# Deepening the attention software pipeline: later copy, value, output and mix stages on PE, ScalarE and VectorE

A Trainium2 kernel in raw Bass, reviewed for correctness before it was run.

## The reference

~~~python
import math
import jax, jax.numpy as jnp
from jax import lax
import numpy as np
D_MODEL = 1024
BATCH = 1
SEQ = 512
DEPTH = 2
DEC_BATCH = 1
DEC_SEQ = 64
PAST_LEN = 256
CHUNK = 64
HEAD_DIM = 64
H_A = 4
KV_A = 2
G_A = H_A // KV_A
WINDOW_A = 128
PREV_A = WINDOW_A // CHUNK
H_B = 4
D_B = HEAD_DIM
H_C = 4
PREV_C = 8
WINDOW_C = PREV_C * CHUNK
C_REL_CLIP = 128
T5_BUCKETS = 32
T5_MAX_DIST = 128
T5_HEADS = H_A + H_B
Q_A = H_A * HEAD_DIM
KVW_A = KV_A * HEAD_DIM
W_B = H_B * 2 * D_B
W_C = H_C * HEAD_DIM
IN_COLS = Q_A + 2 * KVW_A + 3 * W_B + 3 * W_C
MIX_WIDTH = H_A * HEAD_DIM + W_B + W_C
D_FF = -(-8 * D_MODEL // (3 * 256)) * 256
QBLOCK = 128
NEG_INF = -1e30
kernel_name = "hybrid_chunk_streaming_encoder_step"
def rmsnorm(x, g, eps=1e-6):
    xf = x.astype(jnp.float32)
    y = xf * lax.rsqrt(jnp.mean(xf * xf, axis=-1, keepdims=True) + eps)
    return (y * g.astype(jnp.float32)).astype(x.dtype)
def swiglu(h, w_gate, w_up, w_down):
    return (jax.nn.silu(h @ w_gate) * (h @ w_up)) @ w_down
def t5_bucket(rel):
    half = T5_BUCKETS // 2
    max_exact = half // 2
    base = jnp.where(rel > 0, half, 0)
    n = jnp.abs(rel)
    nf = jnp.maximum(n, 1).astype(jnp.float32)
    large = max_exact + (jnp.log(nf / max_exact) / math.log(T5_MAX_DIST / max_exact)
                         * (half - max_exact)).astype(jnp.int32)
    large = jnp.minimum(large, half - 1)
    return base + jnp.where(n < max_exact, n, large)
def t5_bias(table, h0, h1, qpos, kpos):
    b = table[:, h0:h1][t5_bucket(kpos[None, :] - qpos[:, None])]
    return jnp.transpose(b, (2, 0, 1)).astype(jnp.float32)
def clipped_rel_bias(table, qpos, kpos):
    idx = jnp.clip(qpos[:, None] - kpos[None, :], -C_REL_CLIP, C_REL_CLIP) + C_REL_CLIP
    return jnp.transpose(table[idx], (2, 0, 1)).astype(jnp.float32)
def chunk_mask(qpos, kpos, n_prev):
    qc = qpos[:, None] // CHUNK
    kc = kpos[None, :] // CHUNK
    m = (kpos[None, :] >= 0) & (kc <= qc)
    if n_prev is not None:
        m = m & (kc >= qc - n_prev)
    return m
def gqa_attend(q, k, v, bias, mask, sink):
    scale = q.shape[-1] ** -0.5
    s = jnp.einsum('bqhgd,bkhd->bhgqk', q, k).astype(jnp.float32) * scale + bias
    s = jnp.where(mask, s, NEG_INF)
    if sink is None:
        p = jax.nn.softmax(s, axis=-1)
    else:
        sk = sink.astype(jnp.float32)[None, :, :, None, None]
        m = jnp.maximum(jnp.max(s, axis=-1, keepdims=True), sk)
        e = jnp.exp(s - m)
        p = e / (jnp.sum(e, axis=-1, keepdims=True) + jnp.exp(sk - m))
    return jnp.einsum('bhgqk,bkhd->bqhgd', p.astype(v.dtype), v)
def band_prompt(q, k, v, n_prev, bias_fn, sink):
    B, S = q.shape[0], q.shape[1]
    P = n_prev * CHUNK
    kp = jnp.pad(k, ((0, 0), (P, 0), (0, 0), (0, 0)))
    vp = jnp.pad(v, ((0, 0), (P, 0), (0, 0), (0, 0)))
    def one(c):
        s0 = c * CHUNK
        qc = lax.dynamic_slice_in_dim(q, s0, CHUNK, axis=1)
        kc = lax.dynamic_slice_in_dim(kp, s0, P + CHUNK, axis=1)
        vc = lax.dynamic_slice_in_dim(vp, s0, P + CHUNK, axis=1)
        qpos = s0 + jnp.arange(CHUNK)
        kpos = s0 - P + jnp.arange(P + CHUNK)
        return gqa_attend(qc, kc, vc, bias_fn(qpos, kpos), chunk_mask(qpos, kpos, n_prev), sink)
    out = lax.map(one, jnp.arange(S // CHUNK))
    return jnp.moveaxis(out, 0, 1).reshape(B, S, -1)
def band_sample(q, k_new, v_new, k_cache, v_cache, n_prev, bias_fn, sink):
    B, T = q.shape[0], q.shape[1]
    R = k_cache.shape[1]
    kk = jnp.concatenate([k_cache, k_new], axis=1)
    vv = jnp.concatenate([v_cache, v_new], axis=1)
    qpos = PAST_LEN + jnp.arange(T)
    kpos = jnp.concatenate([PAST_LEN - R + jnp.arange(R), PAST_LEN + jnp.arange(T)])
    out = gqa_attend(q, kk, vv, bias_fn(qpos, kpos), chunk_mask(qpos, kpos, n_prev), sink)
    return out.reshape(B, T, -1), kk[:, -R:], vv[:, -R:]
def diff_attend(q, k, v, bias, mask, lam, g, lam_init):
    B, Tq, H = q.shape[0], q.shape[1], q.shape[2]
    Tk = k.shape[1]
    q2 = q.reshape(B, Tq, H, 2, D_B)
    k2 = k.reshape(B, Tk, H, 2, D_B)
    s = jnp.einsum('bqhmd,bkhmd->bhmqk', q2, k2).astype(jnp.float32) * (D_B ** -0.5) + bias[:, None]
    s = jnp.where(mask, s, NEG_INF)
    p = jax.nn.softmax(s, axis=-1)
    a = p[:, :, 0] - lam * p[:, :, 1]
    o = jnp.einsum('bhqk,bkhe->bqhe', a.astype(v.dtype), v)
    return rmsnorm(o, g, 1e-5) * (1.0 - lam_init)
def diff_prompt(q, k, v, bias_fn, lam, g, lam_init):
    B, S = q.shape[0], q.shape[1]
    kpos = jnp.arange(S)
    def one(i):
        s0 = i * QBLOCK
        qb = lax.dynamic_slice_in_dim(q, s0, QBLOCK, axis=1)
        qpos = s0 + jnp.arange(QBLOCK)
        return diff_attend(qb, k, v, bias_fn(qpos, kpos), chunk_mask(qpos, kpos, None), lam, g, lam_init)
    out = lax.map(one, jnp.arange(S // QBLOCK))
    return jnp.moveaxis(out, 0, 1).reshape(B, S, -1)
def split_qkv(proj):
    B, T = proj.shape[0], proj.shape[1]
    sizes = [Q_A, KVW_A, KVW_A, W_B, W_B, W_B, W_C, W_C, W_C]
    offs = np.cumsum(sizes)[:-1].tolist()
    qa, ka, va, qb, kb, vb, qc, kc, vc = jnp.split(proj, offs, axis=-1)
    return (qa.reshape(B, T, KV_A, G_A, HEAD_DIM), ka.reshape(B, T, KV_A, HEAD_DIM),
            va.reshape(B, T, KV_A, HEAD_DIM),
            qb.reshape(B, T, H_B, 2 * D_B), kb.reshape(B, T, H_B, 2 * D_B), vb.reshape(B, T, H_B, 2 * D_B),
            qc.reshape(B, T, H_C, 1, HEAD_DIM), kc.reshape(B, T, H_C, HEAD_DIM), vc.reshape(B, T, H_C, HEAD_DIM))
def setup_inputs(seed: int = 0) -> dict:
    key = jax.random.key(seed)
    ks = jax.random.split(key, 32)
    def nrm(k, shape, s):
        return jax.random.normal(k, shape, jnp.float32) * s
    ra = min(WINDOW_A, PAST_LEN)
    rc = min(WINDOW_C, PAST_LEN)
    return {
        "x_prompt": nrm(ks[0], (BATCH, SEQ, D_MODEL), 1.0),
        "x_sample": nrm(ks[1], (DEC_BATCH, DEC_SEQ, D_MODEL), 1.0),
        "cache_a_k": nrm(ks[2], (DEPTH, DEC_BATCH, ra, KV_A, HEAD_DIM), 1.0),
        "cache_a_v": nrm(ks[3], (DEPTH, DEC_BATCH, ra, KV_A, HEAD_DIM), 1.0),
        "cache_b_k": nrm(ks[4], (DEPTH, DEC_BATCH, PAST_LEN, H_B, 2 * D_B), 1.0),
        "cache_b_v": nrm(ks[5], (DEPTH, DEC_BATCH, PAST_LEN, H_B, 2 * D_B), 1.0),
        "cache_c_k": nrm(ks[6], (DEPTH, DEC_BATCH, rc, H_C, HEAD_DIM), 1.0),
        "cache_c_v": nrm(ks[7], (DEPTH, DEC_BATCH, rc, H_C, HEAD_DIM), 1.0),
        "norm_attn": 1.0 + nrm(ks[8], (DEPTH, D_MODEL), 0.01),
        "w_in": nrm(ks[9], (DEPTH, D_MODEL, IN_COLS), D_MODEL ** -0.5),
        "sinks_a": nrm(ks[10], (DEPTH, H_A), 0.5),
        "lam_q1": nrm(ks[11], (DEPTH, D_B), 0.1),
        "lam_k1": nrm(ks[12], (DEPTH, D_B), 0.1),
        "lam_q2": nrm(ks[13], (DEPTH, D_B), 0.1),
        "lam_k2": nrm(ks[14], (DEPTH, D_B), 0.1),
        "subln_b": 1.0 + nrm(ks[15], (DEPTH, 2 * D_B), 0.01),
        "rel_bias_c": nrm(ks[16], (DEPTH, 2 * C_REL_CLIP + 1, H_C), 0.1),
        "t5_table": nrm(ks[17], (T5_BUCKETS, T5_HEADS), 0.1),
        "w_out": nrm(ks[18], (DEPTH, MIX_WIDTH, D_MODEL), MIX_WIDTH ** -0.5),
        "norm_ffn": 1.0 + nrm(ks[19], (DEPTH, D_MODEL), 0.01),
        "w_gate": nrm(ks[20], (DEPTH, D_MODEL, D_FF), D_MODEL ** -0.5),
        "w_up": nrm(ks[21], (DEPTH, D_MODEL, D_FF), D_MODEL ** -0.5),
        "w_down": nrm(ks[22], (DEPTH, D_FF, D_MODEL), D_FF ** -0.5),
        "norm_final": 1.0 + nrm(ks[23], (D_MODEL,), 0.01),
    }
def reference(x_prompt, x_sample, cache_a_k, cache_a_v, cache_b_k, cache_b_v, cache_c_k, cache_c_v,
              norm_attn, w_in, sinks_a, lam_q1, lam_k1, lam_q2, lam_k2, subln_b, rel_bias_c, t5_table,
              w_out, norm_ffn, w_gate, w_up, w_down, norm_final):
    xp, xs = x_prompt, x_sample
    S = xp.shape[1]
    Bs, T = xs.shape[0], xs.shape[1]
    ra_p = min(WINDOW_A, S)
    rc_p = min(WINDOW_C, S)
    pa_k, pa_v, pb_k, pb_v, pc_k, pc_v = [], [], [], [], [], []
    sa_k, sa_v, sb_k, sb_v, sc_k, sc_v = [], [], [], [], [], []
    for l in range(DEPTH):
        lam_init = 0.8 - 0.6 * math.exp(-0.3 * l)
        lam = (jnp.exp(jnp.sum(lam_q1[l].astype(jnp.float32) * lam_k1[l].astype(jnp.float32)))
               - jnp.exp(jnp.sum(lam_q2[l].astype(jnp.float32) * lam_k2[l].astype(jnp.float32)))
               + lam_init)
        sink = sinks_a[l].reshape(KV_A, G_A)
        rel_c = rel_bias_c[l]
        bias_a = lambda qp, kp: t5_bias(t5_table, 0, H_A, qp, kp).reshape(KV_A, G_A, qp.shape[0], kp.shape[0])
        bias_b = lambda qp, kp: t5_bias(t5_table, H_A, T5_HEADS, qp, kp)
        bias_c = lambda qp, kp: clipped_rel_bias(rel_c, qp, kp)[:, None]
        h = rmsnorm(xp, norm_attn[l])
        qa, ka, va, qb, kb, vb, qc, kc, vc = split_qkv(h @ w_in[l])
        oa = band_prompt(qa, ka, va, PREV_A, bias_a, sink)
        ob = diff_prompt(qb, kb, vb, bias_b, lam, subln_b[l], lam_init)
        oc = band_prompt(qc, kc, vc, PREV_C, bias_c, None)
        xp = xp + jnp.concatenate([oa, ob, oc], axis=-1) @ w_out[l]
        xp = xp + swiglu(rmsnorm(xp, norm_ffn[l]), w_gate[l], w_up[l], w_down[l])
        pa_k.append(ka[:, S - ra_p:]); pa_v.append(va[:, S - ra_p:])
        pb_k.append(kb); pb_v.append(vb)
        pc_k.append(kc[:, S - rc_p:]); pc_v.append(vc[:, S - rc_p:])
        h = rmsnorm(xs, norm_attn[l])
        qa, ka, va, qb, kb, vb, qc, kc, vc = split_qkv(h @ w_in[l])
        oa, na_k, na_v = band_sample(qa, ka, va, cache_a_k[l], cache_a_v[l], PREV_A, bias_a, sink)
        kb_all = jnp.concatenate([cache_b_k[l], kb], axis=1)
        vb_all = jnp.concatenate([cache_b_v[l], vb], axis=1)
        qpos = PAST_LEN + jnp.arange(T)
        kpos = jnp.arange(cache_b_k.shape[2] + T)
        ob = diff_attend(qb, kb_all, vb_all, bias_b(qpos, kpos), chunk_mask(qpos, kpos, None),
                         lam, subln_b[l], lam_init).reshape(Bs, T, -1)
        oc, nc_k, nc_v = band_sample(qc, kc, vc, cache_c_k[l], cache_c_v[l], PREV_C, bias_c, None)
        xs = xs + jnp.concatenate([oa, ob, oc], axis=-1) @ w_out[l]
        xs = xs + swiglu(rmsnorm(xs, norm_ffn[l]), w_gate[l], w_up[l], w_down[l])
        sa_k.append(na_k); sa_v.append(na_v)
        sb_k.append(kb); sb_v.append(vb)
        sc_k.append(nc_k); sc_v.append(nc_v)
    y_prompt = rmsnorm(xp, norm_final)
    y_sample = rmsnorm(xs, norm_final)
    return (y_prompt, y_sample,
            jnp.stack(pa_k), jnp.stack(pa_v), jnp.stack(pb_k), jnp.stack(pb_v), jnp.stack(pc_k), jnp.stack(pc_v),
            jnp.stack(sa_k), jnp.stack(sa_v), jnp.stack(sb_k), jnp.stack(sb_v), jnp.stack(sc_k), jnp.stack(sc_v))
_drawn_inputs = setup_inputs
def setup_inputs(seed=0):
    import zlib
    import numpy as np
    out = dict(_drawn_inputs(seed))
    spreads = {}
    factors = {'norm_attn': 4.429,
     'sinks_a': 64.0,
     'subln_b': 21.597,
     'rel_bias_c': 8.0,
     'norm_ffn': 6.106,
     'norm_final': 195.898,
     'cache_b_k': 8.0,
     'cache_b_v': 8.0}
    for name, (base, spread) in spreads.items():
        noise = np.random.default_rng([zlib.crc32(name.encode()), seed]).standard_normal(out[name].shape)
        drawn = base * np.exp(spread * noise) if base else spread * noise
        out[name] = __import__('jax').numpy.asarray(drawn.astype(out[name].dtype))
    for name, factor in factors.items():
        out[name] = (out[name] * factor).astype(out[name].dtype)
    return out
~~~

## The kernel before

This version passed the check below.

Parts that the change does not touch are left out, as marked.

~~~python
from contextlib import ExitStack
import concourse.bass as bass
from concourse import mybir
F32 = mybir.dt.float32
F32R = mybir.dt.float32r
ALU = mybir.AluOpType
ACT = mybir.ActivationFunctionType
AX_X = mybir.AxisListType.X
P = 128
CHUNK = 64
HD = 64
NEG_INF = -1e30
LAM_INIT = [0.2, 0.8 - 0.6 * 2.718281828459045 ** -0.3]
BACK = 384
WIDE = BACK + P
ROW = WIDE + P
UNIT = 8
class Job:
    def __init__(self, kind, head, block):
        self.kind, self.head, self.block = kind, head, block
        self.sample = block == 4
        self.rows = 64 if self.sample else P
        self.q0 = 4 * P if self.sample else block * P
        self.maps = 2 if kind == "B" else 1
        cached = {"A": 1, "B": 2, "C": 2}[kind]
        if self.sample:
            self.keys = [(True, r, P) for r in range(cached)] + [(False, 4, 64)]
            self.bias0 = 0 if kind == "A" else BACK - cached * P
        elif kind == "A":
            self.keys = [(False, t, P) for t in range(max(block - 1, 0), block + 1)]
            self.bias0 = P * (2 - len(self.keys))
# ... lines 32 to 35 left out
def encoder(nc, ins, outs, bias_rows_dram):
    DEPTH, D, _ = ins["w_in"].shape
    S = ins["x_prompt"].shape[1]
    TS = ins["x_sample"].shape[1]
    T = S + TS
    KD = D // P
    FF = ins["w_gate"].shape[2] // P
    NIN = ins["w_in"].shape[2] // P
    H2 = T // 2
    ST = S // P
    assert (S, TS, KD, NIN, FF) == (512, 64, 8, 22, 22)
    DOWN_SIZES = [8, 8, 6]
    IN0, OUT0 = 0, NIN
    GU0 = OUT0 + KD
    DN0 = GU0 + 2 * FF
    UNITS = DN0 + len(DOWN_SIZES) * KD
    SLOTS = 2
    groups = [(2 + h, [Job("B", h, b) for b in (3, 2, 1, 0, 4)]) for h in range(4)]
    groups += [(6 + i, [Job("C", 2 * i + e, b) for b in (3, 2, 1, 0, 4) for e in range(2)]) for i in range(2)]
    groups += [(i, [Job("A", 2 * i + e, b) for b in (3, 2, 1, 0, 4) for e in range(2)]) for i in range(2)]
    jobs = [j for _, js in groups for j in js]
    NJ = len(jobs)
    tiles = 0
    for n, j in enumerate(jobs):
        j.n, j.s0 = n, tiles
        tiles += j.maps
        j.on_act = n % 2 == 0
    NS = tiles
    for g, (_, js) in enumerate(groups):
        for j in js:
            j.group, j.last = g, j is js[-1]
    for what in (True, False):
        done = 0
        for j in jobs:
            if j.on_act == what:
                done += 2 if j.sample else 1
            if what:
                j.act_copies = done
            else:
                j.dve_copies = done
    ACT_COPIES, DVE_COPIES = jobs[-1].act_copies, jobs[-1].dve_copies
    NG = len(groups)
    TICKS = 7
    ctx = ExitStack()
    with ctx:
        used = []
        def sb_at(name, shape, offset, dt=F32):
            size = 4
            for n in shape[1:]:
                size *= n
            used.append(offset + size)
            return nc.alloc_sbuf_tensor_at(name, shape, dt, offset=BASE + offset)
        BASE = -(-nc.sbuf_base // 64) * 64
        TB = 4 * T
        X0 = 0
        ACT0 = X0 + KD * TB
        XG0 = ACT0 + 2 * FF * TB
        RING0 = XG0 + 2 * KD * TB
        MB0 = RING0 + SLOTS * 3 * UNIT * P * 4
        MA0 = MB0 + 4 * WIDE * 4
        MC0 = MA0 + 4 * 2 * P * 4
        RS0 = MC0 + 4 * WIDE * 4
        AC0 = RS0 + TB
        SM0 = AC0 + 2 * TB
        x = sb_at("x", [P, KD, T], X0)
        ff_hi = sb_at("ff_hi", [P, FF, T], ACT0, F32R)
        ff_lo = sb_at("ff_lo", [P, FF, T], ACT0 + FF * TB, F32R)
        proj = sb_at("proj", [P, NIN, T], ACT0)
        mix_hi = sb_at("mix_hi", [P, KD, T], ACT0 + NIN * TB, F32R)
        mix_lo = sb_at("mix_lo", [P, KD, T], ACT0 + (NIN + KD) * TB, F32R)
        k_rows = sb_at("k_rows", [P, 5, 7 * P], ACT0 + NIN * TB)
        kcT = sb_at("kcT", [P, 13, P], ACT0 + (NIN + 2 * KD) * TB)
        vc = sb_at("vc", [P, 13 * P], ACT0 + (NIN + 2 * KD) * TB + 13 * P * 4)
        x_rows = sb_at("x_rows", [P, 5, D], ACT0)
        TAB0 = ACT0 + NIN * TB
        sel_t5 = sb_at("sel_t5", [32, ROW], TAB0)
        sel_c = sb_at("sel_c", [P, 2, ROW], TAB0 + ROW * 4)
        rows_t5 = sb_at("rows_t5", [8, ROW], TAB0 + 3 * ROW * 4)
        rows_c = sb_at("rows_c", [4 * DEPTH, ROW], TAB0 + 4 * ROW * 4)
        t5 = sb_at("t5", [32, 8], TAB0 + 5 * ROW * 4)
        rel = sb_at("rel", [P, 2, DEPTH, 4], TAB0 + 5 * ROW * 4 + 64)
        lam_in = sb_at("lam_in", [P, 4, DEPTH, HD], TAB0 + 5 * ROW * 4 + 256)
        lam_pr = sb_at("lam_pr", [P, DEPTH, 2, HD], TAB0 + 5 * ROW * 4 + 256 + 4 * DEPTH * HD * 4)
        gain_rows = sb_at("gain_rows", [(2 * DEPTH + 1) * KD + DEPTH, P],
# ... lines 120 to 124 left out
        NPR, NPT = 6, 2
        probs = [sb_at(f"probs{i}", [P, WIDE], p0 + i * WIDE * 4) for i in range(NPR)]
        kc_rows = sb_at("kc_rows", [P, 13 * P], p0)
        probsT = [sb_at(f"probsT{i}", [P, 4, P], p0 + (NPR + i) * WIDE * 4) for i in range(NPT)]
        o_rows = [sb_at("o_rows0", [P, 5, P], p0 + (NPR + NPT) * WIDE * 4), sb_at("o_rows1", [P, 5, P], AC0)]
        y_rows = [sb_at(f"y_rows{i}", [P, D], XG0 + i * D * 4) for i in range(5)]
        raw = [sb_at(f"raw{i}", [P, UNIT, P], RING0 + i * UNIT * P * 4) for i in range(SLOTS)]
# ... lines 132 to 168 left out
        pair = [ctx.enter_context(nc.psum_tensor(f"pair{i}", [P, 2, 512], F32)) for i in range(4)]
# ... lines 170 to 172 left out
        def sem(name):
            return ctx.enter_context(nc.semaphore(name))
# ... lines 175 to 201 left out
        copied_dve = sem("copied_dve")
        pv_done = sem("pv_done")
        o_ready = sem("o_ready")
        o_sq_ready = sem("o_sq_ready")
# ... lines 206 to 245 left out
        NORMS = 2
# ... lines 247 to 287 left out
        LANDS = UNITS // 2 + 1
# ... lines 289 to 383 left out
        def copy_out(copy, j, done):
            full = sum(w == P for _, _, w in j.keys)
            src = bank[3 + j.n % 2].rearrange("p (t c) -> p t c", c=P)
            dst = probsT[j.n % NPT]
            copy(dst[:, 0:full, 0:j.rows], src[:, 0:full, 0:j.rows]).then_inc(done, 1)
            if j.sample:
# ... lines 390 to 396 left out
        def _(act):
# ... lines 398 to 417 left out
            def feed(norm, m):
                act.wait_ge(x_ready, KD * norm + m + 1)
                nc.scalar.activation(xg_hi[:, m, :], x[:, m, :], ACT.Copy,
                                     scale=gains[:, norm * KD + m:norm * KD + m + 1]).then_inc(x_hi_ready, 1)
                act.wait_ge(sq_added, KD * norm + m + 1)
                nc.scalar.activation(sq[:], x[:, m, :], ACT.Square).then_inc(sq_ready, 1)
            def root(norm, src):
                act.wait_ge(sq_total, norm + 1)
                nc.scalar.activation(halves(rstd[:]), src, ACT.Sqrt, bias=eps6[:, 0:1], scale=1.0 / D)\
                    .then_inc(rms_ready, 1)
            act.wait_ge(gains_ready, 1)
            act.wait_ge(consts_ready, 5)
            for m in range(KD):
                feed(0, m)
            act.wait_ge(rows5_done, 2)
            nc.scalar.activation(rows_t5[:, 0:512], bank[4][0:8, :], ACT.Copy, scale=8.0).then_inc(rows_ready, 1)
            nc.scalar.activation(rows_t5[:, 512:ROW], bank[5][0:8, 0:ROW - 512], ACT.Copy, scale=8.0)\
                .then_inc(rows_ready, 1)
            act.wait_ge(rowsc_done, 2)
            nc.scalar.activation(rows_c[:, 0:512], bank[6][0:4 * DEPTH, :], ACT.Copy, scale=8.0)\
                .then_inc(rows_ready, 1)
            nc.scalar.activation(rows_c[:, 512:ROW], bank[7][0:4 * DEPTH, 0:ROW - 512], ACT.Copy, scale=8.0)\
                .then_inc(rows_ready, 1)
            act.wait_ge(lam_step, 4)
            nc.scalar.activation(lam_e[:], lam_s[:], ACT.Exp).then_inc(lam_exp, 1)
            def exps(l, j):
                act.wait_ge(shift_ready, NJ * l + j.n + 1)
                for m in range(j.maps):
                    s = j.s0 + m
                    pr = probs[s % NPR]
                    nc.scalar.activation(pr[0:j.rows, 0:j.width], pr[0:j.rows, 0:j.width], ACT.Exp,
                                         bias=shift[0:j.rows, s:s + 1], scale=0.125,
                                         accum_out=total[0:j.rows, s:s + 1]).then_inc(exp_done, 1)
                if j.kind == "A":
                    a = j.n - (NJ - 20)
                    nc.scalar.activation(sink_e[0:j.rows, a:a + 1], sinks8[0:j.rows, l, j.head:j.head + 1], ACT.Exp,
                                         bias=shift[0:j.rows, s:s + 1], scale=0.125).then_inc(sink_done, 1)
            def copy_probs(l, j):
                if not j.on_act:
                    return
                act.wait_ge(turned, NJ * l + j.n + 1)
                copy_out(nc.scalar.copy, j, copied_act)
            def o_squares(l, j):
                if j.kind != "B":
                    return
                act.wait_ge(o_ready, NJ * l + j.n + 1)
                o = o_rows[j.group % 2][0:j.rows, j.block, :]
                c = 5 * j.head + j.block
                nc.scalar.activation(bank[5 + j.n % 2][0:j.rows, 0:P], o, ACT.Square,
                                     accum_out=o_sq[0:j.rows, c:c + 1]).then_inc(o_sq_ready, 1)
            def mix_hi_out(l, g, part):
                act.wait_ge(mix_turned, 2 * (NG * l + g) + part + 1)
                m = groups[g][0]
                a, b = (0, S) if part == 0 else (S, T)
                if g == 0 and part == 0:
                    act.wait_ge(kv_stored, 16 * (12 * l + 12))
                nc.scalar.activation(mix_hi[:, m, a:b], bank[7][:, 0:b - a], ACT.Copy,
                                     scale=mix_scale[:, l, m:m + 1]).then_inc(mix_hi_ready, 1)
            def layer(l):
                split_hi(l, 0, IN0)
                split_hi(l, 1, IN0)
                root(NORMS * l, pair[2][:, :, 0:H2])
                with act.Fori(1, NIN // 2) as i:
                    for j in range(2):
                        split_hi(l, j, IN0 + 2 * i)
                split_hi(l, 0, OUT0)
                act.wait_ge(bias_stored, 32)
                for n in range(7):
                    act.wait_ge(rows_turned, 14 * l + 2 * n + 2)
                    src = pair[2 + n % 2]
                    nc.scalar.copy(k_rows[:, 0:ST, n * P:(n + 1) * P], src[:, 0, :].rearrange("p (t c) -> p t c", c=P))\
                        .then_inc(k_rows_ready, 1)
                    nc.scalar.copy(k_rows[0:TS, ST, n * P:(n + 1) * P], src[0:TS, 1, 0:P]).then_inc(k_rows_ready, 1)
                for n in range(4):
                    act.wait_ge(kc_turned, 4 * l + n + 1)
                    k = min(4, 13 - 4 * n)
                    nc.scalar.copy(kcT[:, 4 * n:4 * n + k, :],
                                   bank[4 + n][:, 0:k * P].rearrange("p (t c) -> p t c", c=P)).then_inc(kcT_ready, 1)
                for i in range(NJ + TICKS):
                    if i < NJ:
                        exps(l, jobs[i])
                    if 0 <= i - 2 < NJ:
                        copy_probs(l, jobs[i - 2])
                    if 0 <= i - 4 < NJ:
                        o_squares(l, jobs[i - 4])
                    if 0 <= i - 6 < NJ and jobs[i - 6].last:
                        mix_hi_out(l, jobs[i - 6].group, 0)
                        mix_hi_out(l, jobs[i - 6].group, 1)
                def out_step(i, j):
                    if j == 0:
                        split_hi(l, 1, OUT0 + 2 * i)
                    else:
                        split_hi(l, 0, OUT0 + 2 * i + 2)
                    feed(NORMS * l + 1, 2 * i + j)
                for m in range(KD):
                    out_step(m // 2, m % 2)
                def gu_step(f, i, last=False):
                    split_hi(l, 1, GU0 + 2 * f)
                    if f is first_f:
                        root(NORMS * l + 1, pair[2][:, :, 0:H2])
                    split_hi(l, 0, GU0 + 2 * f + 2)
                    act.wait_ge(gate_ready, FF * l + f + 1)
                    nc.scalar.activation(gate[i][:], gate[i][:], ACT.Silu).then_inc(silu_ready, 1)
                    act.wait_ge(prod_ready, FF * l + f + 1)
                    nc.scalar.activation(ff_hi[:, f, :], gate[i][:], ACT.Copy).then_inc(ff_hi_ready, 1)
                first_f = 0
                gu_step(first_f, 0)
                first_f = None
                gu_step(1, 1)
                with act.Fori(1, FF // 2) as i:
                    gu_step(2 * i, 0)
                    gu_step(2 * i + 1, 1)
                def down_step(i, last):
                    for n in range(6):
                        if not (last and n == 5):
                            split_hi(l, (n + 1) % 2, DN0 + 6 * i + (n + 1) // 2 * 2, DOWN_SIZES[(n + 1) % 3])
                        if n % 3 == 2:
                            feed(NORMS * l + 2, 2 * i + n // 3)
                for i in range(KD // 2):
                    down_step(i, i == KD // 2 - 1)
            layers(act, layer)
            root(NORMS * DEPTH, pair[2][:, :, 0:H2])
            for t in range(5):
                rows = P if t < ST else TS
                act.wait_ge(y_turned, t + 1)
                src = pair[t % 2 * 1]
                nc.scalar.copy(y_rows[t][0:rows, :].rearrange("p (a b) -> p a b", a=2), src[0:rows, :, :])\
                    .then_inc(y_rows_ready, 1)
                act.wait_ge(y_rows_ready, t + 1)
# ... lines 547 to 550 left out
        def _(dve):
# ... lines 552 to 592 left out
            LAM_STEPS = 6 + 5 * DEPTH
# ... lines 594 to 597 left out
            def add_bias(l, j):
                for m in range(j.maps):
                    s = j.s0 + m
                    dve.wait_ge(scores_done, NS * l + s + 1)
                    if s == 0:
                        dve.wait_ge(kc_turned, 4 * l + 4)
                    if s >= NPR:
                        dve.wait_ge(turned, NJ * l + users[s - NPR] + 1)
                    bias = {"A": bias_a, "B": bias_b, "C": bias_c}[j.kind]
                    least = sinks8[0:j.rows, l, j.head:j.head + 1] if j.kind == "A" else -3e38
                    nc.vector.tensor_tensor_reduce(
                        probs[s % NPR][0:j.rows, 0:j.width], bank[s % 3][0:j.rows, 0:j.width],
                        bias[0:j.rows, j.head, j.bias0:j.bias0 + j.width], 1.0, least, ALU.add, ALU.max,
                        top[0:j.rows, s:s + 1]).then_inc(biased, 1)
                dve.wait_ge(biased, NS * l + j.s0 + j.maps)
                nc.vector.tensor_scalar(shift[0:j.rows, j.s0:j.s0 + j.maps], top[0:j.rows, j.s0:j.s0 + j.maps],
                                        -0.125, None, ALU.mult).then_inc(shift_ready, 1)
            def weigh(l, j):
                cols = slice(j.s0, j.s0 + j.maps)
                dve.wait_ge(exp_done, NS * l + j.s0 + j.maps)
                if j.kind == "A":
                    a = j.n - (NJ - 20)
                    dve.wait_ge(sink_done, 20 * l + a + 1)
                    nc.vector.tensor_tensor(total[0:j.rows, cols], total[0:j.rows, cols], sink_e[0:j.rows, a:a + 1],
                                            ALU.add).then_inc(sink_added, 1)
                    dve.wait_ge(sink_added, 20 * l + a + 1)
                nc.vector.reciprocal(inv[0:j.rows, cols], total[0:j.rows, cols]).then_inc(inv_ready, 1)
                if j.kind == "B":
                    dve.wait_ge(inv_ready, NJ * l + j.n + 1)
                    r = ratio[0:j.rows, j.n:j.n + 1]
                    nc.vector.scalar_tensor_tensor(out=r, in0=total[0:j.rows, j.s0:j.s0 + 1],
                                                   scalar=neg_lam[0:j.rows, l:l + 1],
                                                   in1=inv[0:j.rows, j.s0 + 1:j.s0 + 2],
                                                   op0=ALU.mult, op1=ALU.mult).then_inc(ratio_ready, 1)
                    dve.wait_ge(ratio_ready, 20 * l + j.n + 1)
                    p1 = probs[j.s0 % NPR][0:j.rows, 0:j.width]
                    p2 = probs[(j.s0 + 1) % NPR][0:j.rows, 0:j.width]
                    nc.vector.scalar_tensor_tensor(out=p1, in0=p2, scalar=r, in1=p1, op0=ALU.mult, op1=ALU.add)\
                        .then_inc(diff_ready, 1)
            def copy_probs(l, j):
                if j.on_act:
                    return
                dve.wait_ge(turned, NJ * l + j.n + 1)
                copy_out(nc.vector.tensor_copy, j, copied_dve)
            def o_out(l, j):
                dve.wait_ge(pv_done, NJ * l + j.n + 1)
                e, w = (0, P) if j.kind == "B" else (HD * (j.head % 2), HD)
                dve.wait_ge(inv_ready, NJ * l + j.n + 1)
                if j.group >= 2 and (j is groups[j.group][1][0]):
                    dve.wait_ge(mix_turned, 2 * (NG * l + j.group - 1))
                nc.vector.tensor_scalar(o_rows[j.group % 2][0:j.rows, j.block, e:e + w],
                                        bank[5 + j.n % 2][0:j.rows, 0:w], inv[0:j.rows, j.s0:j.s0 + 1], None,
                                        ALU.mult).then_inc(o_ready, 1)
            def o_norm(l, g):
                dve.wait_ge(o_rs_ready, 4 * l + g + 1)
                o = o_rows[g % 2]
                scale = o_rs[:, 5 * g:5 * g + 5].unsqueeze(2)
                nc.vector.tensor_tensor(o[:, 0:ST, :], o[:, 0:ST, :], scale[:, 0:ST].broadcast_to([P, ST, P]),
                                        ALU.mult)
                nc.vector.tensor_scalar(o[0:TS, ST, :], o[0:TS, ST, :], o_rs[0:TS, 5 * g + 4:5 * g + 5], None,
                                        ALU.mult).then_inc(o_normed, 1)
            def mix_lo_out(l, g, part):
                dve.wait_ge(mix_hi_ready, 2 * (NG * l + g) + part + 1)
                m = groups[g][0]
                a, b = (0, S) if part == 0 else (S, T)
                nc.vector.scalar_tensor_tensor(out=mix_lo[:, m, a:b], in0=bank[7][:, 0:b - a],
                                               scalar=mix_scale[:, l, m:m + 1], in1=mix_hi[:, m, a:b].bitcast(F32),
                                               op0=ALU.mult, op1=ALU.subtract).then_inc(mix_lo_ready, 1)
            def x_out(l, norm, m, j, unit):
                dve.wait_ge(unit_done, UNITS * l + unit + SLOTS + 1)
                nc.vector.tensor_tensor(halves(x[:, m, :]), pair[j][:, :, 0:H2], halves(x[:, m, :]), ALU.add)\
                    .then_inc(x_ready, 1)
                feed(norm, m)
            users = [j.n for j in jobs for _ in range(j.maps)]
            def layer(l):
                split_lo(l, 0, IN0)
                split_lo(l, 1, IN0)
                inverse_root(NORMS * l)
                proj_out(l, 0, 0)
                def in_step(i):
                    split_lo(l, 0, IN0 + 2 * i)
                    proj_out(l, 1, 2 * i - 1)
                    split_lo(l, 1, IN0 + 2 * i)
                    proj_out(l, 0, 2 * i)
                with dve.Fori(1, NIN // 2) as i:
                    in_step(i)
                split_lo(l, 0, OUT0)
                proj_out(l, 1, NIN - 1)
                for n in range(7):
                    dve.wait_ge(rows_turned, 14 * l + 2 * n + 1)
                    src = pair[n % 2]
                    nc.vector.tensor_copy(v_rows[:, 0:ST, n * P:(n + 1) * P],
                                          src[:, 0, :].rearrange("p (t c) -> p t c", c=P)).then_inc(v_rows_ready, 1)
                    nc.vector.tensor_copy(v_rows[0:TS, ST, n * P:(n + 1) * P], src[0:TS, 1, 0:P])\
                        .then_inc(v_rows_ready, 1)
                dve.wait_ge(bias_t5_ready, 3)
                dve.wait_ge(bias_c_ready, l + 1)
                dve.wait_ge(lam_step, LAM_STEPS)
                for i in range(NJ + TICKS):
                    if i < NJ:
                        add_bias(l, jobs[i])
                    if 0 <= i - 1 < NJ:
                        weigh(l, jobs[i - 1])
                    if 0 <= i - 2 < NJ:
                        copy_probs(l, jobs[i - 2])
                    if 0 <= i - 3 < NJ:
                        o_out(l, jobs[i - 3])
                    if 0 <= i - 5 < NJ and jobs[i - 5].last and jobs[i - 5].kind == "B":
                        o_norm(l, jobs[i - 5].group)
                    if 0 <= i - 6 < NJ and jobs[i - 6].last:
                        mix_lo_out(l, jobs[i - 6].group, 0)
                        mix_lo_out(l, jobs[i - 6].group, 1)
                dve.wait_ge(kv_stored, 16 * 12 * (l + 1))
                for i in range(KD // 2):
                    split_lo(l, 1, OUT0 + 2 * i)
                    x_out(l, NORMS * l + 1, 2 * i, 0, OUT0 + 2 * i)
                    split_lo(l, 0, OUT0 + 2 * i + 2)
                    x_out(l, NORMS * l + 1, 2 * i + 1, 1, OUT0 + 2 * i + 1)
                def gu_step(f, i, first=False):
                    split_lo(l, 1, GU0 + 2 * f)
                    if first:
                        inverse_root(NORMS * l + 1)
                    dve.wait_ge(unit_done, UNITS * l + GU0 + 2 * f + SLOTS + 1)
                    nc.vector.tensor_tensor(halves(gate[i][:]), pair[2 * i][:, :, 0:H2], halves(rstd[:]), ALU.mult)\
                        .then_inc(gate_ready, 1)
                    split_lo(l, 0, GU0 + 2 * f + 2)
                    dve.wait_ge(unit_done, UNITS * l + GU0 + 2 * f + SLOTS + 2)
                    nc.vector.tensor_tensor(halves(up[:]), pair[2 * i + 1][:, :, 0:H2], halves(rstd[:]), ALU.mult)\
                        .then_inc(up_ready, 1)
                    dve.wait_ge(up_ready, FF * l + f + 1)
                    dve.wait_ge(silu_ready, FF * l + f + 1)
                    nc.vector.tensor_tensor(gate[i][:], gate[i][:], up[:], ALU.mult).then_inc(prod_ready, 1)
                    dve.wait_ge(ff_hi_ready, FF * l + f + 1)
                    nc.vector.tensor_tensor(ff_lo[:, f, :], gate[i][:], ff_hi[:, f, :].bitcast(F32), ALU.subtract)\
                        .then_inc(ff_lo_ready, 1)
                gu_step(0, 0, True)
                gu_step(1, 1)
                with dve.Fori(1, FF // 2) as i:
                    gu_step(2 * i, 0)
                    gu_step(2 * i + 1, 1)
                def down_step(i, last):
                    for n in range(6):
                        if not (last and n == 5):
                            split_lo(l, (n + 1) % 2, DN0 + 6 * i + (n + 1) // 2 * 2, DOWN_SIZES[(n + 1) % 3])
                        if n % 3 == 2:
                            x_out(l, NORMS * l + 2, 2 * i + n // 3, n // 3, DN0 + 6 * i + n)
                for i in range(KD // 2):
                    down_step(i, i == KD // 2 - 1)
            layers(dve, layer)
            inverse_root(NORMS * DEPTH)
            for k in range(KD):
                c = 2 * DEPTH * KD + k
                nc.vector.scalar_tensor_tensor(out=x[:, k, :], in0=x[:, k, :], scalar=gains[:, c:c + 1], in1=rstd[:],
                                               op0=ALU.mult, op1=ALU.mult).then_inc(y_ready, 1)
        @block.tensor
        def _(pe):
# ... lines 754 to 762 left out
            NGR = (2 * DEPTH + 1) * KD + DEPTH
# ... lines 764 to 775 left out
            pe.wait_ge(rows_ready, 4)
            def times(acc, j, k0, n, hi, lo, k_in, first, last, l=None, fresh=None):
                for k in range(n):
                    if fresh is not None:
                        pe.wait_ge(fresh[0], fresh[1] + k + 1)
                    for wt, xt in ((w_hi[j], hi), (w_hi[j], lo), (w_lo[j], hi)):
                        for h in range(2):
                            mm = nc.tensor.matmul(
                                acc[:, h, 0:H2], wt[:, k, :], xt[:, k_in + k, h * H2:(h + 1) * H2],
                                start=first and k == 0 and wt is w_hi[j] and xt is hi,
                                stop=last and k == n - 1 and wt is w_lo[j])
                mm.then_inc(unit_done, 1)
            def unit_ready(l, pos):
# ... lines 789 to 796 left out
            def q_of(j, m):
                if j.kind == "A":
                    return j.head % 2, HD * (j.head // 2)
                if j.kind == "B":
                    return 4 + j.head, HD * m
                return 16 + j.head // 2, HD * (j.head % 2)
            K_TILE = {"A": lambda j: 2, "B": lambda j: 8 + j.head, "C": lambda j: 18 + j.head // 2}
            KC_TILE = {"A": lambda j, r: 12, "B": lambda j, r: 2 * j.head + r, "C": lambda j, r: 8 + 2 * (j.head // 2) + r}
            def scores(l, j):
                for m in range(j.maps):
# ... lines 807 to 811 left out
                    out = bank[s % 3]
                    kt = K_TILE[j.kind](j)
                    if j.sample:
                        n = sum(c for c, _, _ in j.keys)
                        c0 = KC_TILE[j.kind](j, 0)
                        nc.tensor.matmul(out[0:j.rows, 0:n * P], q, kcT[lo:lo + HD, c0:c0 + n, :],
                                         start=True, stop=True, skip_group_check=True)
# ... lines 819 to 825 left out
            def turn(l, j):
                if j.kind == "B":
                    pe.wait_ge(diff_ready, 20 * l + j.n + 1)
                else:
                    pe.wait_ge(exp_done, NS * l + j.s0 + j.maps)
                if j.n >= 2:
                    wait_probs_copied(pe, l, jobs[j.n - 2])
                pr = probs[j.s0 % NPR]
                for n, (_, _, w) in enumerate(j.keys):
                    mm = nc.tensor.transpose(bank[3 + j.n % 2][0:w, n * P:n * P + j.rows],
                                             pr[0:j.rows, n * P:n * P + w], ident[0:j.rows, 0:j.rows])
                mm.then_inc(turned, 1)
            def values(l, j):
                wait_probs_copied(pe, l, j)
                if j.n >= 2:
                    pe.wait_ge(o_ready, NJ * l + j.n - 1)
                    if jobs[j.n - 2].kind == "B":
                        pe.wait_ge(o_sq_ready, 20 * l + j.n - 1)
                w = P if j.kind == "B" else HD
                c_new = {"A": HD * (j.head // 2), "B": P + P * j.head, "C": 5 * P + HD * j.head}[j.kind]
                for n, (cached, t, kw) in enumerate(j.keys):
                    if cached:
                        c = {"A": HD * (j.head // 2), "B": P + 4 * P * t + P * j.head,
                             "C": 9 * P + 2 * P * t + HD * j.head}[j.kind]
                        v = vc[:, c:c + w]
                    else:
                        v = v_rows[0:kw, t, c_new:c_new + w]
                    mm = nc.tensor.matmul(bank[5 + j.n % 2][0:j.rows, 0:w], probsT[j.n % NPT][0:kw, n, 0:j.rows], v,
                                          start=n == 0, stop=n == len(j.keys) - 1)
                mm.then_inc(pv_done, 1)
            def mix_turn(l, g):
                if groups[g][1][0].kind == "B":
                    pe.wait_ge(o_normed, 4 * l + g + 1)
                else:
                    pe.wait_ge(o_ready, NJ * l + groups[g][1][-1].n + 1)
                o = o_rows[g % 2]
                if g > 0:
# ... lines 863 to 867 left out
                nc.tensor.transpose(bank[7][:, 0:TS], o[0:TS, ST, :], ident[0:TS, 0:TS]).then_inc(mix_turned, 1)
            def layer(l):
                for j in range(2):
                    unit_ready(l, IN0 + j)
                    times(pair[j], j, 0, KD, xg_hi, xg_lo, 0, True, True,
                          fresh=(x_lo_ready, KD * NORMS * l) if j == 0 else None)
                    if j == 0:
                        norm_sums(NORMS * l)
                with pe.Fori(1, NIN // 2) as i:
                    for j in range(2):
                        unit_ready(l, IN0 + 2 * i + j)
                        pe.wait_ge(proj_ready, NIN * l + 2 * i + j - 1)
                        times(pair[j], j, 0, KD, xg_hi, xg_lo, 0, True, True)
                for n in range(7):
                    for which, tile in (("v", ([3] + [12, 13, 14, 15] + [20, 21])[n]),
                                        ("k", ([2] + [8, 9, 10, 11] + [18, 19])[n])):
                        dst = pair[(0 if which == "v" else 2) + n % 2]
                        if n == 0:
                            pe.wait_ge(proj_ready, NIN * (l + 1))
                        if n >= 2:
                            pe.wait_ge(v_rows_ready if which == "v" else k_rows_ready, 14 * l + 2 * (n - 1))
                        for t in range(ST):
                            nc.tensor.transpose(dst[:, 0, t * P:(t + 1) * P], proj[:, tile, t * P:(t + 1) * P],
                                                ident[:])
                        nc.tensor.transpose(dst[0:TS, 1, 0:P], proj[:, tile, S:T], ident[:]).then_inc(rows_turned, 1)
                pe.wait_ge(kc_landed, 48 * (l + 1))
                pe.wait_ge(k_rows_ready, 14 * (l + 1))
                order = [P + 4 * P * r + P * h for h in range(4) for r in range(2)]
                order += [9 * P + 2 * P * r + P * i for i in range(2) for r in range(2)] + [0]
                for n in range(4):
                    for i, c in enumerate(order[4 * n:4 * n + 4]):
                        mm = nc.tensor.transpose(bank[4 + n][:, i * P:(i + 1) * P], kc_rows[:, c:c + P], ident[:])
                    mm.then_inc(kc_turned, 1)
                pe.wait_ge(kcT_ready, 4 * (l + 1))
                pe.wait_ge(v_rows_ready, 14 * (l + 1))
                pe.wait_ge(vc_landed, 48 * (l + 1))
                for i in range(NJ + TICKS):
                    if i < NJ:
                        scores(l, jobs[i])
                    if 0 <= i - 2 < NJ:
                        turn(l, jobs[i - 2])
                    if 0 <= i - 3 < NJ:
                        values(l, jobs[i - 3])
                    if 0 <= i - 6 < NJ and jobs[i - 6].last:
                        mix_turn(l, jobs[i - 6].group)
                pe.wait_ge(mix_lo_ready, 2 * NG * (l + 1))
                for j in range(2):
                    unit_ready(l, OUT0 + j)
                    times(pair[j], j, 0, KD, mix_hi, mix_lo, 0, True, True)
                with pe.Fori(1, KD // 2) as i:
                    for j in range(2):
                        unit_ready(l, OUT0 + 2 * i + j)
                        pe.wait_ge(x_ready, KD * (NORMS * l + 1) + 2 * i + j - 1)
                        times(pair[j], j, 0, KD, mix_hi, mix_lo, 0, True, True)
                def gu_step(f, i, first):
                    for j in range(2):
                        unit_ready(l, GU0 + 2 * f + j)
                        if first == 0 and j == 0:
                            pe.wait_ge(x_ready, KD * (NORMS * l + 2) - 1)
                        if first == 0 and j == 1:
                            pe.wait_ge(x_ready, KD * (NORMS * l + 2))
                        if first == 1 and j == 0:
                            pe.wait_ge(rms_ready, NORMS * l + 2)
                        if first is None:
                            pe.wait_ge(up_ready if j else gate_ready, FF * l + f - 1)
                        times(pair[2 * i + j], j, 0, KD, xg_hi, xg_lo, 0, True, True,
                              fresh=(x_lo_ready, KD * (NORMS * l + 1)) if first == 0 and j == 0 else None)
                        if first == 0 and j == 0:
                            norm_sums(NORMS * l + 1)
                gu_step(0, 0, 0)
                gu_step(1, 1, 1)
                with pe.Fori(1, FF // 2) as i:
                    gu_step(2 * i, 0, None)
                    gu_step(2 * i + 1, 1, None)
                def down_step(i, first):
                    for n in range(6):
                        unit_ready(l, DN0 + 6 * i + n)
                        if n % 3 == 0:
                            if first:
                                pe.wait_ge(ff_lo_ready, FF * (l + 1))
                            else:
                                pe.wait_ge(x_ready, KD * (NORMS * l + 2) + 2 * i + n // 3 - 1)
                        times(pair[n // 3], n % 2, 0, DOWN_SIZES[n % 3], ff_hi, ff_lo, UNIT * (n % 3),
                              n % 3 == 0, n % 3 == 2)
                down_step(0, True)
                with pe.Fori(1, KD // 2) as i:
# ... lines 954 to 966 left out
INPUTS = ["x_prompt", "x_sample", "cache_a_k", "cache_a_v", "cache_b_k", "cache_b_v", "cache_c_k", "cache_c_v",
          "norm_attn", "w_in", "sinks_a", "lam_q1", "lam_k1", "lam_q2", "lam_k2", "subln_b", "rel_bias_c",
          "t5_table", "w_out", "norm_ffn", "w_gate", "w_up", "w_down", "norm_final"]
OUTPUTS = {
# ... lines 971 to 990 left out
def kernel(**inputs):
# ... lines 992 to 996 left out
    for name, a in [(n, inputs[n]) for n in INPUTS] + list(position_constants().items()):
        a = np.ascontiguousarray(a)
        arrays[f"in_{name}"] = a
        ins[name] = nc.dram_tensor(f"in_{name}", a.shape, mybir.dt.from_np(a.dtype), kind="ExternalInput").ap()
    for name, shape in OUTPUTS.items():
        outs[name] = nc.dram_tensor(f"out_{name}", shape, F32, kind="ExternalOutput").ap()
    bias_rows = nc.dram_tensor("bias_rows", (16, P, ROW), F32, kind="Internal").ap()
# ... lines 1004 to 1007 left out
~~~

## The change

The attention jobs of each layer run as a software pipeline in which every engine works on a different job per tick. The change moves the copy of the transposed probabilities one tick later, the value matmul one tick later, and the output scaling, squares, normalisation and mix stages two ticks later, so that an engine finds its operands ready when it reaches a stage. The transpose now runs ahead of an older value matmul, so the copy into `probsT` gains a wait on `pv_done`. `TICKS` grows so that the longer pipeline drains.

~~~diff
--- before.py
+++ after.py
@@ -74,9 +74,9 @@
             else:
                 j.dve_copies = done
     ACT_COPIES, DVE_COPIES = jobs[-1].act_copies, jobs[-1].dve_copies
     NG = len(groups)
-    TICKS = 7
+    TICKS = 9
     ctx = ExitStack()
     with ctx:
         used = []
         def sb_at(name, shape, offset, dt=F32):
@@ -455,8 +455,10 @@
             def copy_probs(l, j):
                 if not j.on_act:
                     return
                 act.wait_ge(turned, NJ * l + j.n + 1)
+                if j.n >= NPT:
+                    act.wait_ge(pv_done, NJ * l + j.n - NPT + 1)
                 copy_out(nc.scalar.copy, j, copied_act)
             def o_squares(l, j):
                 if j.kind != "B":
                     return
@@ -495,15 +497,15 @@
                                    bank[4 + n][:, 0:k * P].rearrange("p (t c) -> p t c", c=P)).then_inc(kcT_ready, 1)
                 for i in range(NJ + TICKS):
                     if i < NJ:
                         exps(l, jobs[i])
-                    if 0 <= i - 2 < NJ:
-                        copy_probs(l, jobs[i - 2])
-                    if 0 <= i - 4 < NJ:
-                        o_squares(l, jobs[i - 4])
-                    if 0 <= i - 6 < NJ and jobs[i - 6].last:
-                        mix_hi_out(l, jobs[i - 6].group, 0)
-                        mix_hi_out(l, jobs[i - 6].group, 1)
+                    if 0 <= i - 3 < NJ:
+                        copy_probs(l, jobs[i - 3])
+                    if 0 <= i - 6 < NJ:
+                        o_squares(l, jobs[i - 6])
+                    if 0 <= i - 8 < NJ and jobs[i - 8].last:
+                        mix_hi_out(l, jobs[i - 8].group, 0)
+                        mix_hi_out(l, jobs[i - 8].group, 1)
                 def out_step(i, j):
                     if j == 0:
                         split_hi(l, 1, OUT0 + 2 * i)
                     else:
@@ -637,8 +639,10 @@
             def copy_probs(l, j):
                 if j.on_act:
                     return
                 dve.wait_ge(turned, NJ * l + j.n + 1)
+                if j.n >= NPT:
+                    dve.wait_ge(pv_done, NJ * l + j.n - NPT + 1)
                 copy_out(nc.vector.tensor_copy, j, copied_dve)
             def o_out(l, j):
                 dve.wait_ge(pv_done, NJ * l + j.n + 1)
                 e, w = (0, P) if j.kind == "B" else (HD * (j.head % 2), HD)
@@ -697,17 +701,17 @@
                     if i < NJ:
                         add_bias(l, jobs[i])
                     if 0 <= i - 1 < NJ:
                         weigh(l, jobs[i - 1])
-                    if 0 <= i - 2 < NJ:
-                        copy_probs(l, jobs[i - 2])
                     if 0 <= i - 3 < NJ:
-                        o_out(l, jobs[i - 3])
-                    if 0 <= i - 5 < NJ and jobs[i - 5].last and jobs[i - 5].kind == "B":
-                        o_norm(l, jobs[i - 5].group)
-                    if 0 <= i - 6 < NJ and jobs[i - 6].last:
-                        mix_lo_out(l, jobs[i - 6].group, 0)
-                        mix_lo_out(l, jobs[i - 6].group, 1)
+                        copy_probs(l, jobs[i - 3])
+                    if 0 <= i - 5 < NJ:
+                        o_out(l, jobs[i - 5])
+                    if 0 <= i - 7 < NJ and jobs[i - 7].last and jobs[i - 7].kind == "B":
+                        o_norm(l, jobs[i - 7].group)
+                    if 0 <= i - 8 < NJ and jobs[i - 8].last:
+                        mix_lo_out(l, jobs[i - 8].group, 0)
+                        mix_lo_out(l, jobs[i - 8].group, 1)
                 dve.wait_ge(kv_stored, 16 * 12 * (l + 1))
                 for i in range(KD // 2):
                     split_lo(l, 1, OUT0 + 2 * i)
                     x_out(l, NORMS * l + 1, 2 * i, 0, OUT0 + 2 * i)
@@ -905,12 +909,12 @@
                     if i < NJ:
                         scores(l, jobs[i])
                     if 0 <= i - 2 < NJ:
                         turn(l, jobs[i - 2])
-                    if 0 <= i - 3 < NJ:
-                        values(l, jobs[i - 3])
-                    if 0 <= i - 6 < NJ and jobs[i - 6].last:
-                        mix_turn(l, jobs[i - 6].group)
+                    if 0 <= i - 4 < NJ:
+                        values(l, jobs[i - 4])
+                    if 0 <= i - 8 < NJ and jobs[i - 8].last:
+                        mix_turn(l, jobs[i - 8].group)
                 pe.wait_ge(mix_lo_ready, 2 * NG * (l + 1))
                 for j in range(2):
                     unit_ready(l, OUT0 + j)
                     times(pair[j], j, 0, KD, mix_hi, mix_lo, 0, True, True)
~~~

## The check

The check is the build for the chip, then a run in the instruction-level simulator with its race detector on. The run must end, and the outputs must be finite and agree with the reference within bounds. The ways it can end:

A. it passes
B. a data race: two accesses to the same memory (SBUF, PSUM or DRAM) that nothing orders, a PSUM bank conflict among them
C. a semaphore race: a wait that different increments can meet, or an increment or clear that is not ordered with a wait and can change what the wait sees
D. deadlock or hang: instructions wait on each other for ever, whether the build finds the cycle, the simulator stops, or the run times out
E. NaN or inf turns up in an output or on the way
F. wrong values: finite, but they differ from the reference by more than the check allows
G. a read of memory that was never written or still holds another tile's data, or an access out of bounds
H. the build refuses the kernel: no space, an operand or instruction that the hardware rules do not allow, or a check of the builder such as low-precision accumulation
I. the chip stops the program with an error

## The review, before the run

New order in tick i:
- PE: scores(i), turn(i-2), values(i-4), mix_turn(i-8).
- ScalarE: exps(i), copy(i-3), squares(i-6), mix_hi(i-8).
- VectorE: add_bias(i), weigh(i-1), copy(i-3), o_out(i-5), o_norm(i-7), mix_lo(i-8).

**probsT reuse (least trusted).** There are two tiles (`NPT` = 2).
- Before, values(j-2) ran in PE tick j+1 and turn(j) in tick j+2, so `turned` alone proved the tile free.
- Now both fall in tick j+2 and turn(j) is issued first, so `turned` no longer covers that read.
- The added wait, `pv_done >= NJ * l + j.n - NPT + 1`, is exactly the completion of job j-2. Both copy_probs functions have it.
- Jobs 0 and 1 skip it. The previous layer's values precede `mix_lo_ready` at its end, and everything since.
- Even jobs always use ScalarE, bank 3 and `probsT[0]`; odd jobs use VectorE, bank 4 and `probsT[1]`. No tile has two writing engines.

**Banks 3 and 4.** turn(j) waits for the copies of j-2. They run in tick j+1 and turn(j) in tick j+2, so the wait looks backward.

**Banks 5 and 6.** values(j) runs in PE tick j+4.
- It waits for `o_ready` of j-2 (VectorE tick j+3) and, for B jobs, `o_sq_ready` of j-2 (ScalarE tick j+4, the same tick).
- The same-tick wait needs a cycle check. ScalarE first runs exps(j+4), which needs add_bias(j+4) and scores(j+4), and PE issues those scores before values(j).
- It then runs copy(j+1), which needs turned(j+1) and pv_done(j-1), both from PE tick j+3. There is no cycle.
- At the B to C boundary, jobs 20 and 21 still test the squares of 18 and 19.

**Copies against pv_done.** copy(i-3) in tick i waits for values(i-5), which is PE tick i-1. Those values need copies from tick i-2, outputs from VectorE tick i-2 and squares from ScalarE tick i-1. None of these needs VectorE tick i.

**probs ring.** add_bias in tick i waits for the transpose of the tile six back. Among B jobs that is job i-3, turned in PE tick i-1. turn keeps its offset, so this is unchanged, as are the score banks `s % 3`.

**o_rows.** Group g+2 of a B run writes first in VectorE tick 5g+15. mix_turn of group g is in PE tick 5g+12, and the wait `2 * (NG * l + j.group - 1)` covers groups up to g. Ten-job groups leave more room. o_norm at offset 7 follows the last square at offset 6, and mix_turn at offset 8 follows o_norm.

**Bank 7.** mix_turn, mix_hi_out and mix_lo_out all stay in one tick at offset 8. The VectorE and ScalarE work ahead of them needs only PE tick i-1 or scores(i), which PE has already issued, so the handshake cannot close a loop.

**Drain.** NJ = 60, and `range(NJ + 9)` reaches i = 68. The last mix needs i = 67. All three engines share `TICKS`.

**Semaphores.** `pv_done` is incremented only by PE, in job order, 60 per layer. ScalarE is a new waiter on it, not a new incrementer. No total changes.

**After the loop.** PE still waits for `mix_lo_ready` of every group before the output projection. `x_ready` therefore still follows every read of `probs`, `probsT` and `v_rows` before later stages reuse memory.

**Shapes, layouts, numerics.** No operand, address, dtype or arithmetic step changes. `NPT` and `pv_done` are defined outside the engine functions, so the names resolve.

The remaining risk is in omitted code, such as the producer of `o_rs_ready` or the body of `wait_probs_copied`. Nothing shown ties either to a fixed tick.

A 92%, B 3%, C 1%, D 2%, E 0.5%, F 0.5%, G 0.5%, H 0.3%, I 0.2%

Forecast: A.

## The result

The version passed the check.

## Which parts matter

Each of these was run through the same check:

- the change without its part at lines 78 to 78 (from `TICKS = 7`) of the kernel before: deadlocked ("DeadlockException: Deadlock detected! / simulate(): machine quiescent with 19 timeline(s) still parked — deadlock: /   core 0 I-1071: parked on SemWait { wait: SyncWait { sync_type: semaphore, id: 138, ant_name: Some("x_ready"), wait_mode: sem_ge_imm, wait_value: Some(9), wait_reg: None }, receive_overhead_ns: 8 }")
- the change without its part at lines 459 to 459 (from `copy_out(nc.scalar.copy, j, copied_act)`) of the kernel before: failed with a data race ("RaceCondition: Single-core race (core 0) / WRITE(probsT0_78) without proper synchronization with prior op READ(probsT0_78) which is PE instruction #1592, but this WRITE is only synchronized with PE instructions through #1591. / Prior Instruction I-5657 :  PE Matmult wait:S[o_ready]>=55 out=[dt.float32@pair2_set+512:[[1024, 128], [1, 64]]] in=[dt.float32@v_rows_70_set+64:[[4480, 128], [1, 64]], dt.float32@probsT0_78_set:[[512, 128], [1, 128]]] start_tensor_calc=True stop_tensor_calc=True tile_size=(128, 128) tile_position=(0, 0)  update:S[pv_done]++1")
- the change without its part at lines 641 to 641 (from `copy_out(nc.vector.tensor_copy, j, copied_dve)`) of the kernel before: failed with a data race ("RaceCondition: Single-core race (core 0) / WRITE(probsT1_79) without proper synchronization with prior op READ(probsT1_79) which is PE instruction #1588, but this WRITE is only synchronized with PE instructions through #1587. / Prior Instruction I-5649 :  PE Matmult wait:S[o_ready]>=54 out=[dt.float32@pair3_set:[[1024, 128], [1, 64]]] in=[dt.float32@v_rows_70_set+64:[[4480, 128], [1, 64]], dt.float32@probsT1_79_set:[[512, 128], [1, 128]]] start_tensor_calc=True stop_tensor_calc=False tile_size=(128, 128) tile_position=(0, 0) ")

## Why

**Why the drain is long enough.** NJ is 60 and the last `mix_turn`, `mix_hi_out` and `mix_lo_out` run at i = 59 + 8 = 67. `TICKS = 9` makes the range end at i = 68. With `TICKS = 7` it ends at 66, so group 7 is never mixed on any of the three engines and `mix_lo_ready` stops at 14 in layer 0.

After its loop, PE meets `pe.wait_ge(mix_lo_ready, 2 * NG * (l + 1))`, which asks for 16, before the first `times` of the output projection. VectorE, past its own loop, needs `unit_done` from that `times` in `x_out`. The run with 7 deadlocked. It names a wait on `x_ready` for 9, which is what ScalarE's `feed(NORMS * l + 1, 0)` asks in layer 0, after its loop: 8 + 0 + 1. The message does not name the engine, but this is the expected downstream end of that chain.

**Why `probsT` is safe.** In PE tick j+2, `turn(l, j)` is now issued before `values(l, j-2)`. `turned` for job j therefore does not show that the read of `probsT[j.n % NPT]` by job j-2 is over. The added `wait_ge(pv_done, NJ * l + j.n - NPT + 1)` is exactly job j-2's completion.

The two removal runs decide this, and their numbers show where the wait is indispensable.
- Without the ScalarE wait, the prior read waits on `o_ready` for 55. `values` asks for `NJ * l + j.n - 1`, so this is layer 0, job 56. The next user of `probsT0` is job 58, copied in tick 61.
- Without the VectorE wait, the value is 54, so job 55. The next user of `probsT1` is job 57, copied in tick 60.

Instruction numbers agree. PE order is turn(57) with one transpose, values(55) with two matmuls, turn(58) with two transposes, values(56) with one. That places #1587 at turn(57), #1588 at values(55), #1591 at the end of turn(58) and #1592 at values(56).

Both reports fall at i ≥ 60, where `if i < NJ` has switched off new jobs. Before that another chain covers the read: VectorE's `add_bias` waits for `scores_done` of job i, and PE issues `scores(i)` after values(i-5). ScalarE reaches the same point through `shift_ready` in `exps`. For the copy of job i-3, job i-5 is the previous user of its tile. So in steady state the new wait repeats an existing order; in the drain it is the only one. That nothing earlier was reported fits this, though the chain is read from the code.

**PSUM banks.** Banks 3 and 4 are guarded by `wait_probs_copied` for job j-2 in `turn`. Banks 5 and 6 are guarded by `o_ready` and, after B jobs, `o_sq_ready` for job j-2. These are counted by job, so moving ticks leaves them valid. Bank 7 keeps its three stages in one tick.

**`o_rows`.** For B groups g = 0 to 2 the next writer of a tile is in VectorE tick 5g+15 (for g = 3 it is later, in tick 35), and the earlier group's `mix_turn` is in PE tick 5g+12. The `mix_turned` wait orders them.

**No cycle.** The copy in tick i waits for values(i-5), in PE tick i-1. The pass confirms that the waits can be met.

**Not settled.** No run shows whether each two-tick shift is needed, whether `mix_hi_out` at another offset would hang, or whether the pipeline is faster: not run.

## On a chip

The pass says nothing about speed on a chip, and no chip run is shown. The Trainium skill's PSUM page says overlapping accesses by two engines to one bank and quadrant are not stalled by the hardware but raise an error, so the chip depends on the same job-counted semaphores; the code attaches those shown here to the producing instructions.

## The review in hindsight

The forecast was right. The deciding step was the `probsT` paragraph: it saw that turn(j) now precedes values(j-2) in the same PE tick, matched the added `pv_done` value to job j-2, and checked that both copy functions carry the wait. Both removal runs raced on exactly these tiles. The drain count, "The last mix needs i = 67", was also borne out by the deadlock with 7.

One gap is real. The review did not ask in which ticks the new wait is the only guard. It did not notice that `scores_done`, through `add_bias` and `exps`, already orders the copy after values(j-2) while new jobs start, so that the wait is decisive only from i = 60. The code showed it: `if i < NJ` ends that chain. The verdict does not change, but a reviewer testing whether the wait could be dropped would not have known from it which ticks to look at.

## What to carry to other kernels

When a software pipeline gets deeper, list every order that held only because two stages ran in a certain sequence on one engine, and give each that the new sequence no longer keeps a wait counted by job. Check the drain separately: stages guarded by `if i < NJ` stop there and take their incidental ordering with them, which is where both removal runs raced. Recount the trips as the last job's index plus the deepest offset plus one (59 + 8 + 1 = 68 here), because a loop of 67 trips, one short, left the final group unfinished and deadlocked the next phase.
